# A change to a kernel

A Trainium2 kernel in raw Bass. Each change is traced through the code before it is run; then its result is given, and at the end why.

## The inputs

From the reference program:

~~~python
D_MODEL = 1024
BATCH = 1
SEQ = 512
DEPTH = 2
GRID_W = 64
CTX_LEN = 256
N_MIXERS = 2
HEAD_DIM = 64
N_Q_HEADS = D_MODEL // HEAD_DIM
N_KV_HEADS = N_Q_HEADS // 4
GQA_GROUP = N_Q_HEADS // N_KV_HEADS
Q_DIM = N_Q_HEADS * HEAD_DIM
KV_DIM = N_KV_HEADS * HEAD_DIM
WINDOW = 128
ATTN_BLOCK = 128
ROPE_THETA = 10000.0
ROPE_AXIS_DIM = HEAD_DIM // 2
CONV_WIDTH = 3
D_FF_DENSE = 2816
N_EXPERTS = 8
TOP_K = 2
D_FF_EXPERT = 3584
MOE_BLOCK = 128
LN_EPS = 1e-5
MASK_VALUE = -1e30
DEEPNORM_ALPHA = (2 * DEPTH) ** 0.25
DEEPNORM_BETA = (8 * DEPTH) ** -0.25
N_ATTN_LAYERS = (DEPTH + N_MIXERS - 1) // N_MIXERS
N_CONV_LAYERS = DEPTH // N_MIXERS
N_DENSE_LAYERS = (DEPTH + 1) // 2
N_MOE_LAYERS = DEPTH // 2
kernel_name = 'hybrid_window_gqa_shortconv_moe_dit'
_drawn_inputs = setup_inputs
def setup_inputs(seed: int = 0) -> dict:
    key = jax.random.key(seed)
    ks = jax.random.split(key, 22)
    D = D_MODEL
    def nrm(k, shape, scale):
        return jax.random.normal(k, shape, jnp.float32) * scale
    return {
        'x': nrm(ks[0], (BATCH, SEQ, D), 1.0),
        'c': nrm(ks[1], (BATCH, D), 1.0),
        'ctx': nrm(ks[2], (BATCH, CTX_LEN, D), 1.0),
        'c_ctx': nrm(ks[3], (D,), 1.0),
        'w_mod': nrm(ks[4], (DEPTH, D, 6 * D), 0.5 * D ** -0.5),
        'b_mod': nrm(ks[5], (DEPTH, 6 * D), 0.01),
        'ln_g': 1.0 + nrm(ks[6], (DEPTH, 2, D), 0.02),
        'ln_b': nrm(ks[7], (DEPTH, 2, D), 0.02),
        'attn_w_qkv': nrm(ks[8], (N_ATTN_LAYERS, D, Q_DIM + 2 * KV_DIM), D ** -0.5),
        'attn_w_o': nrm(ks[9], (N_ATTN_LAYERS, Q_DIM, D), Q_DIM ** -0.5 * DEEPNORM_BETA),
        'attn_sink': nrm(ks[10], (N_ATTN_LAYERS, N_Q_HEADS), 0.5),
        'conv_w_in': nrm(ks[11], (N_CONV_LAYERS, D, 3 * D), D ** -0.5),
        'conv_w': nrm(ks[12], (N_CONV_LAYERS, CONV_WIDTH, D), CONV_WIDTH ** -0.5),
        'conv_w_out': nrm(ks[13], (N_CONV_LAYERS, D, D), D ** -0.5 * DEEPNORM_BETA),
        'ffn_w1': nrm(ks[14], (N_DENSE_LAYERS, D, D_FF_DENSE), D ** -0.5),
        'ffn_w3': nrm(ks[15], (N_DENSE_LAYERS, D, D_FF_DENSE), D ** -0.5),
        'ffn_w2': nrm(ks[16], (N_DENSE_LAYERS, D_FF_DENSE, D), D_FF_DENSE ** -0.5 * DEEPNORM_BETA),
        'moe_router': nrm(ks[17], (N_MOE_LAYERS, D, N_EXPERTS), D ** -0.5),
        'moe_w1': nrm(ks[18], (N_MOE_LAYERS, N_EXPERTS, D, D_FF_EXPERT), D ** -0.5),
        'moe_w3': nrm(ks[19], (N_MOE_LAYERS, N_EXPERTS, D, D_FF_EXPERT), D ** -0.5),
        'moe_w2': nrm(ks[20], (N_MOE_LAYERS, N_EXPERTS, D_FF_EXPERT, D), D_FF_EXPERT ** -0.5 * DEEPNORM_BETA),
    }
def setup_inputs(seed=0):
    import zlib
    import numpy as np
    out = dict(_drawn_inputs(seed))
    spreads = {}
    factors = {'ctx': 6.689, 'c_ctx': 3.238, 'b_mod': 6.411, 'attn_sink': 64.0}
    for name, (base, spread) in spreads.items():
        noise = np.random.default_rng([zlib.crc32(name.encode()), seed]).standard_normal(out[name].shape)
        drawn = base * np.exp(spread * noise) if base else spread * noise
        out[name] = __import__('jax').numpy.asarray(drawn.astype(out[name].dtype))
    for name, factor in factors.items():
        out[name] = (out[name] * factor).astype(out[name].dtype)
    return out
~~~

## The kernel

This version passes the check below. Parts that the changes do not touch are left out, as marked.

~~~python
from contextlib import ExitStack, contextmanager
import concourse.bass as bass
from concourse import mybir
F32 = mybir.dt.float32
F32R = mybir.dt.float32r
I32 = mybir.dt.int32
U32 = mybir.dt.uint32
ALU = mybir.AluOpType
ACT = mybir.ActivationFunctionType
AX = mybir.AxisListType
P = 128
D = 1024
KD = D // P
T = 512
CTX = 256
HD = 64
NH = 16
NKV = 4
FF = 2816
NE = 8
FE = 3584
UNIT = 2048
BLK = 128
NBLK = T // BLK
WIN = 3 * BLK
NKEY = CTX + WIN
FF_PARTS = (8, 6, 8)
GROUPS = FE // 512
# ... lines 29 to 34 stand in the diff
MASKED = -1e30
DOWN6 = ([0, 1], [2, 3, 4], [5, 6, 7])
NPAIR = NBLK * NH // 2
# ... lines 38 to 44 left out
MOD_A = 8
MOD_E = 12
MOD_B = 4
# ... lines 48 to 57 left out
N_RC = 272
class Turns:
    def __init__(self):
        self.at, self.levels = {}, []
    def n(self, key):
        v = self.at.get(key, 0) + 1
        self.at[key] = v
        for i, per in self.levels:
            if per.get(key):
                v = i * per[key] + v
        return v
    def skip(self, key, k):
        self.at[key] = self.at.get(key, 0) + k
# ... lines 71 to 74 left out
    def loop(self, eng, count, per, start=0):
        before = dict(self.at)
        with eng.Fori(start, start + count) if isinstance(count, int) else eng.Fori(0, count) as i:
            self.levels.append((i - start if start else i, per))
            yield i
            self.levels.pop()
        for key in set(per) | set(self.at):
            did = self.at.get(key, 0) - before.get(key, 0)
            assert did == per.get(key, 0), (key, did, per.get(key, 0))
            if isinstance(count, int):
                self.at[key] = before.get(key, 0) + count * did
def program(nc, small, xT_in, ctxT_in, rope, maskin, rconst, lnrow, w_mod, w_pre, w_moe, out):
    with ExitStack() as ctx:
        def sem(name):
            return ctx.enter_context(nc.semaphore(name))
        base = 16512
        limit = 229344
        cur = [base]
        def put(name, shape, dt, at=None):
            size = 4
            for s in shape[1:]:
                size *= s
            off = cur[0] if at is None else at
            t = nc.alloc_sbuf_tensor_at(name, shape, dt, offset=off)
            if at is None:
                cur[0] += size
                assert cur[0] <= limit, (name, cur[0])
            else:
                assert at + size <= limit, (name, at + size)
            return t
        RAW = [put(f"raw{i}", [P, UNIT], F32) for i in range(4)]
        o_hi = cur[0]
        HI = [put(f"hi{i}", [P, UNIT], F32R) for i in range(3)]
        o_lo = cur[0]
        LO = [put(f"lo{i}", [P, UNIT], F32R) for i in range(3)]
        o_xz = cur[0]
        XZ = put("xz", [P, KD, T], F32)
        o_ah = cur[0]
        AH = put("ah", [P, KD, T], F32R)
        o_al = cur[0]
        AL = put("al", [P, KD, T], F32R)
        SMALL = put("small", [P, N_SM], F32)
        MOD = put("mod", [P, 2, 2 * 48], F32)
# ... lines 118 to 123 stand in the diff
        LSUM = put("lsum", [P, NH], F32)
        ES = put("es", [P, NH], F32)
        RS = put("rs", [P, NH], F32)
        NSINK = put("nsink", [P, NH], F32)
        CWG = put("cwg", [P, 3, 2], F32)
        cur[0] = (cur[0] + 63) // 64 * 64
        r2 = cur[0]
        Q = put("q", [P, KD, T], F32, r2)
        CX = put("cx", [P, KD, CTX], F32, r2)
        K = put("k", [P, 2, T], F32, r2 + 16384)
# ... lines 134 to 164 left out
        assert r2 + 47104 + 28672 <= limit and r2 + 45152 <= o
        HF = put("hf", [P, KD, T], F32, o_ah)
        HT = put("ht", [P, 4, D], F32, o_al)
        XTH = put("xth", [P, KD, CAP], F32R, o_xz)
        XTL = put("xtl", [P, KD, CAP], F32R, o_xz + 8192)
        XR = put("xr", [P, 4, D], F32, r2)
        RAW += [put(f"raw{i}", [P, UNIT], F32, r2 + 16384 + 8192 * (i - 4)) for i in (4, 5)]
        XG = put("xg", [P, 2, D], F32, r2 + 32768)
        HH = put("hh", [P, 2, CAP], F32R, r2 + 40960)
# ... lines 174 to 179 stand in the diff
        LOB = put("lob", [P, 2, KD, 256], F32R, o_al)
        HI5 = put("hi5", [P, UNIT], F32R, r2 + 49152)
        LO5 = put("lo5", [P, UNIT], F32R, r2 + 57344)
        RT = put("rt", [P, N_RC], F32, r2 + 45088)
        ZT = put("zt", [P, D], F32, r2 + 46176)
# ... lines 185 to 189 left out
        MSB = put("msb", [P, 2 * MOD_B, 256], F32, r2 + 50272)
        o = r2 + 65536
        LG = put("lg", [P, 4, NE], F32, o + 1088)
        MX = put("mx", [P, 4, 8], F32, o + 1216)
        IX = put("ix", [P, 4, 8], U32, o + 1344)
        IXF = put("ixf", [P, 4, 2], F32, o + 1472)
        OH = put("oh", [P, 2, 4, NE], F32, o + 1504)
        MM = put("mm", [P, 4, NE], F32, o + 1760)
        DD = put("dd", [P, 4, 4], F32, o + 1888)
# ... lines 199 to 213 stand in the diff
        YG = [[put(f"yg{i}{c}", [P, D], F32, base + 16384 + 8192 * i + 4096 * c) for c in range(2)] for i in range(2)]
        ZF = [put(f"zf{i}", [P, D], F32, base + 32768 + 4096 * i) for i in range(4)]
        BST = put("bst", [P, 2, 6], F32, base + 49152)
# ... lines 217 to 223 stand in the diff
        raw_used = [sem(f"raw_used{i}") for i in range(6)]
        hi_ready = [sem(f"hi_ready{i}") for i in range(6)]
        unit_done = [sem(f"unit_done{i}") for i in range(3)]
        pair_free = [sem(f"pair_free{i}") for i in range(3)]
        modw_in, pool_step, mod_sums = sem("w_mod_in"), sem("pool_step"), sem("mod_sums")
        mod_full, mrow_ready = sem("mod_full"), sem("mrow_ready")
        mod_free = sem("mod_free")
        silp_zero, sel_ready, alpha_done, cg_ready = map(sem, ("silp_zero", "sel_ready", "alpha_done", "cg_ready"))
        dve_step = sem("dve_step")
        silc_ready, idr_ready = sem("silc_ready"), sem("idr_ready")
        xz_ready, hf_ready = sem("xz_ready"), sem("hf_ready")
        tmp_ready, ah_ready, al_ready = map(sem, ("tmp_ready", "ah_ready", "al_ready"))
        ctx_tmp, cxh_ready, cxl_ready = map(sem, ("ctx_tmp", "cxh_ready", "cxl_ready"))
        kv_ready, rope_done = sem("kv_ready"), sem("rope_done")
        mid_done, s_full, nm_ready, pr_ready = sem("mid_scores_done"), sem("scores_full"), sem("max_ready"), sem("probs_ready")
        pt_full, pta_ready, ptd_ready, av_done = map(sem, ("pt_full", "pta_ready", "ptd_ready", "av_done"))
        sa_ready, es_ready, rs_ready, rb_full = map(sem, ("sink_arg_ready", "sink_exp_ready", "rsum_ready", "rsum_rows_full"))
        rrow_ready, nt_ready, oh_ready, ol_ready = map(sem, ("rsum_rows_ready", "attn_out_ready", "oh_ready", "ol_ready"))
        z_ready, sq_ready, stats_in, stats_full, m2_ready, var_ready, sd_ready = map(sem, (
            "z_ready", "sq_ready", "stats_in", "stats_full", "m2_ready", "var_ready", "sd_ready"))
        sg_ready, f_ready, fh_ready, fl_ready = map(sem, ("silu_ready", "f_ready", "fh_ready", "fl_ready"))
        cs_ready, yc_ready = sem("cs_ready"), sem("yc_ready")
        lg_full, mask_ready, pos_full, gate_in, gate_exp = map(sem, (
            "logits_full", "choice_ready", "pos_full", "gate_in", "gate_exp"))
        tr_full, tr_free = sem("rows_full"), sem("rows_free")
        dest_ready, routed = sem("dest_ready"), sem("routed")
        zero_ready, zeroed, scattered = sem("zero_ready"), sem("zeroed"), sem("scattered")
# ... lines 251 to 256 stand in the diff
        dg_ready, g2_full, g2_ready = sem("dg_ready"), sem("g2_full"), sem("g2_ready")
        yg_in = [sem(f"yg_in{i}") for i in range(2)]
        yg_free = sem("yg_free")
        z_part, n_ready, zg_ready, out_last = map(sem, ("z_part", "n_ready", "zg_ready", "out_last"))
        v_ready, sdf_ready, out_ready, out_done = map(sem, ("v_ready", "sdf_ready", "out_ready", "out_done"))
# ... lines 262 to 264 left out
        ident = sm("ident")
# ... lines 266 to 274 left out
        def raw8(s):
            return RAW[s][:].rearrange("p (k n) -> p k n", k=KD)
# ... lines 277 to 279 left out
        def ring_per(units):
            per = {}
            for r in SLOT[units]:
# ... lines 283 to 294 stand in the diff
        def times(per, n):
            return {k: v * n for k, v in per.items()}
        def window(b):
# ... lines 298 to 400 left out
        def attention_pe(pe):
# ... lines 402 to 404 left out
            def scores(s):
# ... lines 406 to 408 left out
                first, last = win[0] * BLK, (win[-1] + 1) * BLK
                def part(f, c, n, keys):
                    rows_ = slice(HD * f, HD * f + HD)
# ... lines 412 to 439 left out
            def row_sums(t):
                pe.wait_ge(rs_ready, t + 1)
                for q in range(2):
                    for f in range(2):
                        h = batch_cols(t).start + 2 * q + f
                        ins = pe.matmul(PSF[HD * f:HD * f + HD, ROWS_AT + q * BLK:ROWS_AT + (q + 1) * BLK],
                                        RS[:, h:h + 1].to_broadcast([P, HD]), ident, start=True, stop=True,
                                        skip_group_check=True, tile_position=(0, HD * f))
                return ins
            def turn(p, g):
# ... lines 450 to 455 left out
            def values(p, chunks):
                b, kp, n = p // 8, p % 8 // 4, n_keys(p)
                for c in chunks:
                    for f in range(2):
# ... lines 460 to 462 left out
                        ins = pe.matmul(PS[HD * f:HD * f + HD, 7, (p % 2) * BLK:(p % 2 + 1) * BLK], v,
                                        PTS[p % 2][:, n * f + c, :], start=(c == 0), stop=(c == n - 1),
                                        skip_group_check=True, tile_position=(0, HD * f))
# ... lines 466 to 500 left out
        def _(sp):
            t = Turns()
            sp.dma_start(SMALL[:], small).then_inc(small_in, 16)
            def load(slot, src):
                sp.wait_ge(raw_used[slot], t.n(("raw", slot)))
                sp.dma_start(RAW[slot][:], src).then_inc(raw_loaded[slot], 16)
# ... lines 507 to 515 left out
            sp.dma_start(COS[:], rope[:, 0:T]).then_inc(rope_in, 16)
            sp.dma_start(SIN[:], rope[:, T:2 * T]).then_inc(rope_in, 16)
# ... lines 518 to 523 left out
            for name, count, units in SEGMENTS[2:]:
                per = {k: v for k, v in ring_per(units).items() if k[0] == "raw"}
                if count > 1:
                    with t.loop(sp, count, per) as i:
                        for j, r in enumerate(SLOT[units]):
                            load(r, w_pre[bass.ds(i * units + (u0 + j), 1), :, :].rearrange("o p n -> (o p) n"))
                else:
                    for j, r in enumerate(SLOT[units]):
                        load(r, w_pre[u0 + j])
                u0 += count * units
# ... lines 534 to 564 stand in the diff
            for i in range(4):
                sp.wait_ge(out_ready, i + 1) if i < 3 else sp.wait_ge(out_last, 1)
                sp.dma_start(outv[i], ZF[i][:]).then_inc(out_done, 16)
            sp.wait_ge(out_done, 64)
        @block.gpsimd
        def _(pool):
            pool.wait_ge(ol_ready, 4 * NBLK)
            pool.dma_start(RT[:], rconst).then_inc(rc_in, 16)
            pool.wait_ge(zero_ready, 1)
            with pool.Fori(0, N_ROWS // P) as a:
                pool.dma_start(xg_d[bass.ds(a * P, P), :], ZT[:]).then_inc(zeroed, 16)
            with pool.Fori(NE * CAP // P, N_ROWS // P) as a:
                pool.dma_start(yg_d[bass.ds(a * P, P), :], ZT[:]).then_inc(zeroed, 16)
            pool.wait_ge(zeroed, 16 * (N_ROWS + MAX_OVER * CAP) // P)
# ... lines 579 to 587 left out
            for u in range(n_units):
                n, slot = u // MOD_B, u % (2 * MOD_B)
# ... lines 590 to 594 left out
                pool.tensor_tensor(MT[:], w[:, 0:4], w[:, 4:8], ALU.add).then_inc(pool_step, 1)
# ... lines 596 to 598 left out
                pool.tensor_tensor(MT[:, 0:2], MT[:, 0:2], MT[:, 2:4], ALU.add).then_inc(pool_step, 1)
                pool.wait_ge(pool_step, u * 4 + 3)
                pool.tensor_tensor(MSB[:, slot:slot + 1, :], MT[:, 0:1, :], MT[:, 1:2, :], ALU.add).then_inc(pool_step, 1)
                pool.wait_ge(pool_step, u * 4 + 4)
                pool.sem_inc(mod_sums, 1)
            pool.sem_inc(raw_used[3], 1)
            pool.wait_ge(dest_ready, 1)
            pool.wait_ge(tr_free, 4)
            for c in range(2):
                for i in range(4):
                    pool.indirect_dma_start(xg_d[:, :], bass.IndirectOffsetOnAxis(ap=DI[:, c, i:i + 1], axis=0),
                                            HT[:, i, :], None).then_inc(scattered, 16)
            pool.wait_ge(scattered, 16 * 8)
# ... lines 612 to 644 stand in the diff
                pool.wait_ge(n_ready, i + 1)
                pool.tensor_tensor(ZF[i][:], ZF[i][:], LNR[:, 0, :], ALU.mult).then_inc(zg_ready, 1)
                pool.wait_ge(zg_ready, i + 1)
                pool.tensor_tensor(ZF[i][:], ZF[i][:], LNR[:, 1, :], ALU.add).then_inc(out_ready, 1)
        @block.scalar
        def _(act):
            t = Turns()
            def full_split(r, h):
                act.wait_ge(raw_loaded[r], t.n(("raw", r)) * 16)
                act.wait_ge(unit_done[h], t.n(("hs", h)))
                act.activation(HI[h][:], RAW[r][:], ACT.Copy).then_inc(hi_ready[h], 1)
            def done(h):
                act.wait_ge(unit_done[h], t.n(("ud", h)) + 1)
            for s in raw_used:
                act.sem_inc(s, 1)
            for s in unit_done:
                act.sem_inc(s, 1)
            for s in pair_free:
# ... lines 663 to 668 stand in the diff
            act.wait_ge(silp_zero, 1)
            act.activation(SILP[:, :, 0:2], sm("cc").rearrange("p (k v) -> p k v", v=2), ACT.Silu).then_inc(silc_ready, 1)
            act.activation(IDR[:], ident, ACT.Copy).then_inc(idr_ready, 1)
            def mod_row(p):
                act.wait_ge(raw_used[2 * (p % 2) + 1], 2 + p // 2)
                act.activation(MP[p][:], PS[:, p, :], ACT.Copy).then_inc(mrow_ready, 1)
# ... lines 675 to 680 left out
            def mod_part(e):
                act.wait_ge(raw_used[3], 4 + e)
                act.wait_ge(mod_full, 1)
                act.activation(MP[e][:], PS[:, 6, :], ACT.Copy).then_inc(mrow_ready, 1)
            cnt = {"tmp": 0}
# ... lines 686 to 720 left out
            for name, count, units in SEGMENTS:
# ... lines 722 to 759 left out
                for j, h in enumerate(svs):
# ... lines 761 to 767 left out
                    if name == "kv" and j == 1:
# ... lines 769 to 774 left out
                        act.sem_inc(pair_free[2], 1)
# ... lines 776 to 784 left out
                if name == "co":
                    layer_norm(3)
                    for k in range(KD):
                        act.wait_ge(tmp_ready, cnt["tmp"] + k + 1)
                        act.activation(HF[:, k, :], XZ[:, k, :], ACT.Identity, bias=COEF[:, 3, 1, k:k + 1],
                                       scale=COEF[:, 3, 0, k:k + 1]).then_inc(hf_ready, 1)
                        act.wait_ge(hf_ready, k + 1)
                        scale_x(3, k)
# ... lines 793 to 799 stand in the diff
            high(1)
            act.wait_ge(gate_in, 1)
            act.activation(DD[:, 1, :], DD[:, 0, :], ACT.Exp).then_inc(gate_exp, 1)
            for i in range(8):
                act.wait_ge(tr_full, i + 1)
                dst = HT[:, i, :] if i < 4 else XR[:, i - 4, :]
                act.activation(dst.rearrange("p (b n) -> p b n", b=2), PS[:, 2 + 2 * (i % 2):4 + 2 * (i % 2), :],
                               ACT.Copy).then_inc(tr_free, 1)
            act.wait_ge(tr_free, 8)
            act.sem_inc(pair_free[1], 1)
            act.sem_inc(pair_free[2], 1)
            act.wait_ge(routed, 1)
            act.wait_ge(unit_done[2], t.n(("hs", 2)))
            act.preload_act_table(ACT.Silu)
            def silu(q):
                act.wait_ge(up_done[q], t.n(("up", q)))
# ... lines 816 to 821 stand in the diff
                act.wait_ge(xt_full, t.n("xt"))
                act.activation(XTH[:, 2 * q:2 * q + 2, :].rearrange("p k n -> p (k n)"), PS[:, q, :],
                               ACT.Copy).then_inc(xth_ready, 1)
            def result(r):
                act.wait_ge(y_full, r)
                act.wait_ge(ys_free, r)
                act.activation(YS[:, 0, :].rearrange("p (b n) -> p b n", b=2), PS[:, 4:6, :], ACT.Copy).then_inc(ys_a, 1)
# ... lines 829 to 852 left out
            turn = dict(RAW_TURN)
            turn.update({("up", 0): 1, ("up", 1): 1, "ht": 2})
            turn_e = times(turn, GROUPS)
            turn_e["xt"] = 4
# ... lines 857 to 860 left out
            with t.loop(act, NE - 1, turn_e) as e:
                with t.loop(act, GROUPS - 1, turn):
                    group()
                group(e + 1)
# ... lines 865 to 870 stand in the diff
                    for j in range(5):
                        high(j)
                    for i in range(4):
                        token_tiles(i)
                    with t.loop(act, GROUPS - 1, turn):
# ... lines 876 to 878 left out
            act.activation(G2R[:].rearrange("p (b n) -> p b n", b=2), PS[:, 0:2, :], ACT.Copy).then_inc(g2_ready, 1)
            for i in range(4):
                act.wait_ge(yg_in[i % 2], 32 * (i // 2 + 1))
                act.activation(ZF[i][:], YG[i % 2][0][:], ACT.Copy, scale=GA[:, 0, i:i + 1]).then_inc(z_part, 1)
# ... lines 883 to 885 left out
        def _(dve):
            t = Turns()
            def step(ins):
                ins.then_inc(dve_step, 1)
                dve.wait_ge(dve_step, t.n("step"))
# ... lines 891 to 896 left out
            def mod_batch(n):
                first = MOD_A + MOD_E + n * MOD_B
# ... lines 899 to 1011 left out
            for name, count, units in SEGMENTS:
# ... lines 1013 to 1026 left out
                elif name == "q":
                    per = dict(ringp)
                    per.update({"step": 6, "rope": 4, ("rel", id(pair_free[0])): 1, ("rel", id(pair_free[1])): 1})
                    with t.loop(dve, count, per) as i:
                        for j, h in enumerate(svs):
# ... lines 1032 to 1035 left out
                            for c in range(2):
                                dst = Q[:, bass.ds(i * 4 + (2 * j + c), 1), :].rearrange("p o n -> p (o n)")
# ... lines 1038 to 1099 left out
                else:
# ... lines 1101 to 1109 left out
                    tiles = DOWN6 if name == "dn1" else [[2 * j, 2 * j + 1] for j in range(4)]
# ... lines 1111 to 1113 left out
                    for j, h in enumerate(svs):
# ... lines 1115 to 1118 left out
                        for k in tiles[j]:
                            bank = k % 4
                            ins = residual(k, PS[:, bank, :], gate)
                            if lastpart:
# ... lines 1123 to 1125 left out
                                if k % 2:
                                    dve.sem_inc(pair_free[bank // 2], 1)
                                sums(k)
                            else:
                                step(ins)
                                if k % 2:
                                    dve.sem_inc(pair_free[bank // 2], 1)
                    if lastpart:
                        stage = {"o": 1, "dn2": 2, "co": 3}[name]
                        norm_start(stage)
                        dve.sem_inc(mod_free, 1)
# ... lines 1137 to 1140 left out
                        else:
                            for k in range(KD):
                                dve.tensor_tensor(XZ[:, k, :], XZ[:, k, :], RSTD[:], ALU.mult).then_inc(tmp_ready, 1)
# ... lines 1144 to 1150 stand in the diff
            dve.tensor_copy(LG[:, 0:2, :], PS[:, 0:2, 0:NE])
            step(dve.tensor_copy(LG[:, 2:4, :], PS[:, 6:8, 0:NE]))
            dve.sem_inc(pair_free[0], 1)
# ... lines 1154 to 1162 left out
            dve.tensor_tensor(MM[:], OH[:, 0], OH[:, 1], ALU.add).then_inc(mask_ready, 1)
            dve.tensor_tensor(DD[:, 0, :], MX[:, :, 1], MX[:, :, 0], ALU.subtract).then_inc(gate_in, 1)
            dve.wait_ge(gate_exp, 1)
            step(dve.tensor_scalar(DD[:, 2, :], DD[:, 1, :], 1.0, None, ALU.add))
            step(dve.reciprocal(GA[:, 0, :], DD[:, 2, :]))
            step(dve.tensor_tensor(GA[:, 1, :], DD[:, 1, :], GA[:, 0, :], ALU.mult))
            dve.wait_ge(pos_full, 1)
            step(dve.tensor_copy(RF[:, 0:8], PS[:, 0, 32:40]))
# ... lines 1171 to 1176 stand in the diff
                dve.tensor_tensor(PB[:, i, :], PS[:, 0, 8 * i:8 * i + 8], RT[:, 264:272], ALU.add)
                ins = dve.tensor_tensor(PT1[:, i, :], PT1[:, i, :], ADJ[:], ALU.mult)
            step(ins)
            dve.sem_inc(pair_free[0], 1)
            step(dve.tensor_tensor(PB[:], PB[:], PT1[:], ALU.add))
            for c in range(2):
                step(dve.tensor_tensor(PT1[:], OH[:, c], PB[:], ALU.mult))
                step(dve.tensor_reduce(DF[:, c, :], PT1[:], AX.X, ALU.add))
            dve.tensor_copy(DI[:], DF[:]).then_inc(dest_ready, 1)
            step(dve.tensor_copy(RF[:, 11:12], OV[:, 1, 7:8]))
# ... lines 1187 to 1193 stand in the diff
                dve.wait_ge(se_ready, t.n("se"))
                dve.tensor_tensor(HE[:], SE[:], up_view(q, 1), ALU.mult).then_inc(he_ready, 1)
            def hidden(q):
                dve.wait_ge(hh_ready, t.n("hh"))
                dve.tensor_tensor(HL[:].rearrange("p a n -> p (a n)"), PS[:, 2 * q, :],
                                  HH[:].rearrange("p a n -> p (a n)").bitcast(F32), ALU.subtract).then_inc(hl_ready, 1)
# ... lines 1200 to 1205 stand in the diff
            def result(r):
                dve.wait_ge(y_full, r)
                dve.wait_ge(ys_free, r)
                dve.tensor_copy(YS[:, 1, :].rearrange("p (b n) -> p b n", b=2), PS[:, 6:8, :]).then_inc(ys_b, 1)
# ... lines 1210 to 1234 left out
            turn = {("hs", h): 1 for _, h in WHERE.values()}
# ... lines 1236 to 1251 left out
            n_over = dve.value_load(RI[0:1, 11:12], min_val=0, max_val=MAX_OVER)
# ... lines 1253 to 1298 left out
        def _(pe):
# ... lines 1300 to 1326 left out
            def mod_unit(r, outs):
                pe.wait_ge(raw_loaded[r], t.n(("raw", r)) * 16)
                for k in range(KD):
                    j = 32 * (k % 4)
                    ins = pe.matmul(outs[j:j + 32, :], SILP[:, k, :], raw8(r)[:, k, :], start=(k < 4), stop=(k >= 4),
                                    skip_group_check=True, tile_position=(0, j))
# ... lines 1333 to 1354 left out
            def mod_cols(e):
# ... lines 1356 to 1358 left out
                for c in range(4):
                    at = 4 * e + c
                    ins = pe.matmul(PS[:, 7, at:at + 1], MP[e][:, c * P:(c + 1) * P], SEL[:, 0:1], start=True, stop=True,
                                    skip_group_check=True)
# ... lines 1363 to 1378 left out
            for name, count, units in SEGMENTS:
# ... lines 1380 to 1384 left out
                if name == "kv":
                    for r, h, j in pos:
# ... lines 1387 to 1400 left out
                        else:
                            pair(2)
                            for m in range(6):
                                bank, col = 3 + m // 2, (m % 2) * 256
# ... lines 1405 to 1480 left out
            def rows(i):
# ... lines 1482 to 1485 left out
                src = HF if i < 4 else XZ
# ... lines 1487 to 1499 left out
            for j in range(4):
                ins = pe.matmul(PS[:, 0, 32:40], ones, MM[:, j, :], start=(j == 0), stop=(j == 3),
                                skip_group_check=True)
# ... lines 1503 to 1507 left out
            def arrived(j):
                r, _ = WHERE[j]
                pe.wait_ge(raw_used[r], t.n(("raw", r)) + 1)
            def token_tiles(i):
                q = XT_ORDER[i]
                for k in (2 * q, 2 * q + 1):
                    for s in range(2):
# ... lines 1515 to 1524 stand in the diff
                    for i, k in enumerate(ks):
                        if r is not None and s == 0 and i % 2 == 0:
                            pe.wait_ge(xtl_ready, r * 4 - (3 - i // 2))
# ... lines 1528 to 1545 stand in the diff
                        for b in range(2):
                            ins = three(PS[:, 4 + 2 * s + b, :], HH[:, k, cols_], HL[:, k, cols_],
                                        hi[:, k, b * 512:(b + 1) * 512], lo[:, k, b * 512:(b + 1) * 512],
                                        first and k == 0, True)
# ... lines 1550 to 1598 stand in the diff
                                skip_group_check=True)
            ins.then_inc(g2_full, 1)
def kernel(**inputs):
# ... lines 1602 to 1619 left out
    up = np.stack([w1, w3], axis=2).reshape(FF // P, P, UNIT)
# ... lines 1621 to 1631 left out
    for name, count, units in SEGMENTS:
# ... lines 1633 to 1644 left out
    def put(name, v):
        lo, hi = SM[name]
        small[:, lo:hi] = v.reshape(P, hi - lo)
# ... lines 1648 to 1687 left out
~~~

## The check

Each version is built for the chip and then run in the instruction-level simulator with its race detector on. The run must end, and the outputs must be finite and agree with the reference within bounds. A version can fail by a data race, a semaphore race, a deadlock, NaN or inf, wrong values, a read of memory that it has not written, or a refusal by the build. The simulator fills memory that was never written with NaN and refuses most reads of bytes that still belong to an earlier tile. The race detector takes semaphore waits and drains, with what follows from them, as order. Queue order serves between TensorE's matmuls and transposes, except in the row-tile case below; on another engine it does not order a compute instruction's write after an earlier compute instruction's read, whatever the distance. It also counts as data races, when nothing orders them, two engines on one PSUM bank and 32-partition quadrant, reads included; two matmuls from different row tiles of one tiling mode into one bank and quadrant; and two Pool instructions in which different Q7 cores both read or both write the same 16 partitions, the cores being counted from each operand's start partition. A wait on an engine's compute instruction covers its earlier compute instructions. Most reads of SBUF or PSUM bytes last written under another tensor's name are refused, padding included.

## Change 1, to the kernel above

~~~diff
--- before.py
+++ after.py
@@ -29,6 +29,9 @@
 CAP = 256
 MAX_OVER = 2 * T // (CAP + 1)
 N_ROWS = (NE + MAX_OVER) * CAP
+PIECE = 32
+PIECES = 2
+N_YROWS = N_ROWS + NE * PIECES * PIECE
 ALPHA = 4 ** 0.25
 EPS = 1e-5
 SCALE = HD ** -0.5
@@ -118,6 +121,7 @@
         COEF = put("coef", [P, 4, 4, KD], F32)
         CG = put("cg", [P, KD], F32)
         SILC = put("silc", [P, KD, 2], F32)
+        o_idr = cur[0]
         IDR = put("idr", [P, P], F32R)
         NRM = put("nrm", [P, NH], F32)
         NM = put("nm", [P, NH], F32)
@@ -174,6 +178,8 @@
         HL = put("hl", [P, 2, CAP], F32R, r2 + 43008)
         SE = put("se", [P, 2, CAP], F32, r2 + 45056)
         HE = put("he", [P, 2, CAP], F32, r2 + 47104)
+        RAWP = [put("rawp0", [P, 2, KD, 256], F32, base), put("rawp1", [P, 2, KD, 256], F32, r2 + 16384)]
+        HTF = put("htf", [P, 2, PIECES * PIECE], F32, o_idr)
         HIA = put("hia", [P, 2, KD, 256], F32R, o_hi)
         LOA = put("loa", [P, 2, KD, 256], F32R, o_lo)
         HIB = put("hib", [P, 2, KD, 256], F32R, o_ah)
@@ -199,15 +205,19 @@
         PB = put("pb", [P, 4, NE], F32, o + 1952)
         PT1 = put("pt1", [P, 4, NE], F32, o + 2080)
         DF = put("df", [P, 2, 4], F32, o + 2208)
-        RF = put("rf", [P, 16], F32, o + 2240)
-        OV = put("ov", [P, 3, NE], F32, o + 2304)
-        ADJ = put("adj", [P, NE], F32, o + 2400)
+        OV = put("ov", [P, 3, NE], F32, o + 2240)
+        ADJ = put("adj", [P, NE], F32, o + 2336)
+        RF = put("rf", [P, 28], F32, o + 2368)
+        BEYOND = put("beyond", [P, 4, NE], F32, o)
+        SHIFT = put("shift", [P, 2, NE], F32, o + 128)
+        XTF = put("xtf", [P, KD, PIECES * PIECE], F32, o)
         YS = put("ys", [P, 2, D], F32, r2 + 68608)
-        o = r2 + 68000 // 32 * 32
+        o = r2 + 68096
         DI = put("di", [P, 2, 4], U32, o)
         GA = put("ga", [P, 2, 4], F32, o + 32)
-        RI = put("ri", [P, 16], I32, o + 64)
-        assert o + 128 <= limit
+        RI = put("ri", [P, 28], I32, o + 64)
+        DIY = put("diy", [P, 2, 4], U32, o + 192)
+        assert o + 224 <= r2 + 68608
         LNR = put("lnr", [P, 2, D], F32, base)
         G2R = put("g2r", [P, D], F32, base + 8192)
         DG = put("dg", [P, KD, P], F32, base + 12288)
@@ -217,7 +227,7 @@
         BAG = put("bag", [P, 4], F32, base + 49280)
         PS = ctx.enter_context(nc.psum_tensor("ps", [P, 8, 512], F32))
         xg_d = nc.dram_tensor("dispatched_x", [N_ROWS, D], F32).ap()
-        yg_d = nc.dram_tensor("expert_y", [N_ROWS, D], F32).ap()
+        yg_d = nc.dram_tensor("expert_y", [N_YROWS, D], F32).ap()
         small_in, xin, cxin, rope_in, mask_in, rc_in, lnr_in = map(sem, (
             "small_in", "x_in", "ctx_in", "rope_in", "mask_in", "routing_const_in", "lnrow_in"))
         raw_loaded = [sem(f"raw_loaded{i}") for i in range(6)]
@@ -251,6 +261,9 @@
         ht_full = sem("ht_full")
         xg_in, xt_full, xth_ready, xtl_ready = map(sem, ("xg_in", "xt_full", "xth_ready", "xtl_ready"))
         se_ready, he_ready, hh_ready, hl_ready = map(sem, ("se_ready", "he_ready", "hh_ready", "hl_ready"))
+        load_turn = sem("load_turn")
+        up_raw_free = [sem("up_first_raw_free"), sem("up_second_raw_free")]
+        down_raw_free = [sem("down_first_raw_free"), sem("down_second_raw_free")]
         up_done = [sem("up_first_done"), sem("up_second_done")]
         y_full, ys_a, ys_b, ys_free, y_out = map(sem, ("y_full", "ys_a", "ys_b", "ys_free", "y_out"))
         y_done, pool_turn = sem("expert_y_done"), sem("pool_turn")
@@ -283,12 +296,15 @@
                 for key in ("raw", "hs", "ud"):
                     per[(key, r)] = per.get((key, r), 0) + 1
             return per
-        WHERE = {0: (0, 0), 1: (1, 1), 5: (2, 5), 2: (3, 3), 3: (4, 4), 4: (5, 2)}
+        WHERE = {0: (0, 0), 1: (1, 1), 5: (2, 5), 4: (3, 2), 2: (4, 3), 3: (5, 4)}
+        RAW_OF = {0: RAWP[0][:, 0], 1: RAWP[0][:, 1], 2: RAWP[1][:, 0], 3: RAWP[1][:, 1], 4: raw8(3), 5: raw8(2)}
+        FREED = {0: up_raw_free[0], 2: up_raw_free[1], 4: down_raw_free[0], 5: down_raw_free[1]}
         HI_OF = {0: HIA[:, 0], 1: HIA[:, 1], 2: HIB[:, 0], 3: HIB[:, 1], 4: HI[2][:].rearrange("p (k n) -> p k n", k=KD),
                  5: HI5[:].rearrange("p (k n) -> p k n", k=KD)}
         LO_OF = {0: LOA[:, 0], 1: LOA[:, 1], 2: LOB[:, 0], 3: LOB[:, 1], 4: LO[2][:].rearrange("p (k n) -> p k n", k=KD),
                  5: LO5[:].rearrange("p (k n) -> p k n", k=KD)}
         RAW_TURN = {("raw", r): 1 for r in range(6)}
+        LOAD_TURN = {**RAW_TURN, **{("freed", j): 1 for j in FREED}}
         XT_ORDER = (0, 1, 3, 2)
         def up_view(q, half):
             return PS[:, 2 * q:2 * q + 2, 256 * half:256 * half + 256]
@@ -534,31 +550,38 @@
             t.skip(("raw", 3), 1)
             def unit(i):
                 return w_moe[bass.ds(i, 1), :, :].rearrange("o p n -> (o p) n") if not isinstance(i, int) else w_moe[i]
+            def expert_unit(j, src):
+                if j in FREED:
+                    sp.wait_ge(FREED[j], t.n(("freed", j)))
+                    sp.sem_inc(load_turn, 1)
+                slot = WHERE[j][0]
+                sp.wait_ge(raw_used[slot], t.n(("raw", slot)))
+                sp.dma_start(RAW_OF[j].rearrange("p k n -> p (k n)"), src).then_inc(raw_loaded[slot], 16)
             def first_units(at, units):
                 for j in units:
-                    load(WHERE[j][0], unit(at + j))
+                    expert_unit(j, unit(at + j))
             def next_units(at):
                 for j in (0, 1):
-                    load(WHERE[j][0], unit(at + (6 + j)))
-                load(WHERE[5][0], unit(at + 5))
+                    expert_unit(j, unit(at + (6 + j)))
+                expert_unit(5, unit(at + 5))
                 for j in (2, 3, 4):
-                    load(WHERE[j][0], unit(at + (6 + j)))
-            first_units(0, (0, 1, 2))
+                    expert_unit(j, unit(at + (6 + j)))
+            first_units(0, (0, 1, 4))
             sp.wait_ge(stats_in, 3)
-            first_units(0, (3, 4))
+            first_units(0, (2, 3))
             sp.wait_ge(routed, 1)
             sp.wait_ge(xg_in, 16)
-            with t.loop(sp, NE * GROUPS - 1, RAW_TURN) as g:
+            with t.loop(sp, NE * GROUPS - 1, LOAD_TURN) as g:
                 next_units(g * 6)
-            load(WHERE[5][0], unit((NE * GROUPS - 1) * 6 + 5))
+            expert_unit(5, unit((NE * GROUPS - 1) * 6 + 5))
             n_over = sp.value_load(RI[0:1, 11:12], min_val=0, max_val=MAX_OVER)
             with sp.If(n_over > 0):
-                with t.loop(sp, n_over, times(RAW_TURN, GROUPS)) as x:
+                with t.loop(sp, n_over, times(LOAD_TURN, GROUPS)) as x:
                     e = sp.value_load(RI[0:1, bass.ds(x + 8, 1)], min_val=0, max_val=NE - 1)
                     first_units(e * (6 * GROUPS), (0, 1, 2, 3, 4))
-                    with t.loop(sp, GROUPS - 1, RAW_TURN) as g:
+                    with t.loop(sp, GROUPS - 1, LOAD_TURN) as g:
                         next_units(e * (6 * GROUPS) + g * 6)
-                    load(WHERE[5][0], unit(e * (6 * GROUPS) + (6 * GROUPS - 1)))
+                    expert_unit(5, unit(e * (6 * GROUPS) + (6 * GROUPS - 1)))
             sp.wait_ge(y_done, 1)
             sp.dma_start(LNR[:], lnrow.rearrange("p (a n) -> p a n", a=2)).then_inc(lnr_in, 16)
             outv = out[0].rearrange("(t p) d -> t p d", p=P)
@@ -612,33 +635,40 @@
             def rows(buf, i):
                 at = slice(i * CAP, (i + 1) * CAP) if isinstance(i, int) else bass.ds(i * CAP, CAP)
                 return buf[at, :].rearrange("(s p) n -> p s n", p=P)
-            def store(i, n):
+            def store(i, n, landed, pieces):
                 pool.wait_ge(ys_a, n + 1)
                 pool.wait_ge(ys_b, n + 1)
                 pool.sem_inc(pool_turn, 1)
                 pool.dma_start(rows(yg_d, i), YS[:]).then_inc(y_out, 16)
-                pool.wait_ge(y_out, n * 16)
+                if pieces:
+                    at = i * (PIECES * PIECE) + N_ROWS
+                    for c in range(4):
+                        dst = yg_d[bass.ds(at, PIECES * PIECE), c * 256:(c + 1) * 256]
+                        pool.dma_start(dst.rearrange("(a p) n -> p a n", a=PIECES),
+                                       YS[c * PIECE:(c + 1) * PIECE, 1, 0:512].rearrange("p (a n) -> p a n", a=PIECES)
+                                       ).then_inc(y_out, 16)
+                pool.wait_ge(y_out, landed)
                 pool.sem_inc(ys_free, 1)
             pool.wait_ge(routed, 1)
             pool.dma_start(XG[:], rows(xg_d, 0)).then_inc(xg_in, 16)
-            with pool.Fori(0, NE - 1) as e:
+            with pool.Fori(0, NE) as e:
                 pool.wait_ge(xt_full, e * 4 + 4)
                 pool.sem_inc(pool_turn, 1)
                 pool.dma_start(XG[:], rows(xg_d, e + 1)).then_inc(xg_in, 16)
-                store(e, e + 1)
-            store(NE - 1, NE)
+                store(e, e + 1, e * 80 + 80, True)
             n_over = pool.value_load(RI[0:1, 11:12], min_val=0, max_val=MAX_OVER)
             with pool.If(n_over > 0):
+                pool.wait_ge(xt_full, NE * 4 + 4)
                 with pool.Fori(0, n_over) as x:
                     pool.dma_start(XG[:], rows(xg_d, x + NE)).then_inc(xg_in, 16)
-                    store(x + NE, x + (NE + 1))
+                    store(x + NE, x + (NE + 1), x * 16 + (NE * 80 + 16), False)
             pool.sem_inc(y_done, 1)
             for i in range(4):
                 if i >= 2:
                     pool.wait_ge(yg_free, i - 1)
                 for c in range(2):
                     pool.indirect_dma_start(YG[i % 2][c][:, :], None, yg_d[:, :],
-                                            bass.IndirectOffsetOnAxis(ap=DI[:, c, i:i + 1], axis=0)
+                                            bass.IndirectOffsetOnAxis(ap=DIY[:, c, i:i + 1], axis=0)
                                             ).then_inc(yg_in[i % 2], 16)
             pool.wait_ge(lnr_in, 16)
             for i in range(3):
@@ -663,6 +693,8 @@
                 act.sem_inc(s, 1)
             act.sem_inc(mod_free, 1)
             act.sem_inc(ys_free, 1)
+            for s in up_raw_free + down_raw_free:
+                act.sem_inc(s, 1)
             act.sem_inc(ys_a, 1)
             act.wait_ge(small_in, 16)
             act.activation(SILC[:].rearrange("p k v -> p (k v)"), sm("cc"), ACT.Silu)
@@ -793,7 +825,7 @@
             def high(j):
                 r, h = WHERE[j]
                 act.wait_ge(raw_loaded[r], t.n(("raw", r)) * 16)
-                act.activation(HI_OF[j], raw8(r), ACT.Copy).then_inc(hi_ready[h], 1)
+                act.activation(HI_OF[j], RAW_OF[j], ACT.Copy).then_inc(hi_ready[h], 1)
             act.wait_ge(unit_done[0], t.n(("hs", 0)))
             high(0)
             act.wait_ge(unit_done[1], t.n(("hs", 1)))
@@ -816,6 +848,8 @@
                 act.activation(SE[:], up_view(q, 0), ACT.Silu).then_inc(se_ready, 1)
             def hidden(q):
                 act.wait_ge(ht_full, t.n("ht"))
+                act.activation(HTF[:], PS[:, 2 * q, :].rearrange("p (k n) -> p k n", k=2)[:, :, P:P + PIECES * PIECE],
+                               ACT.Copy)
                 act.activation(HH[:].rearrange("p a n -> p (a n)"), PS[:, 2 * q, :], ACT.Copy).then_inc(hh_ready, 1)
             def token_tiles(i):
                 q = XT_ORDER[i]
@@ -865,6 +899,7 @@
             with t.loop(act, GROUPS - 1, turn):
                 group()
             last_group(NE)
+            t.skip("xt", 4)
             n_over = act.value_load(RI[0:1, 11:12], min_val=0, max_val=MAX_OVER)
             with act.If(n_over > 0):
                 with t.loop(act, n_over, turn_e) as x:
@@ -1144,7 +1179,7 @@
             def low_part(j):
                 r, h = WHERE[j]
                 dve.wait_ge(hi_ready[h], t.n(("hs", h)))
-                dve.tensor_tensor(LO_OF[j], raw8(r), HI_OF[j].bitcast(F32), ALU.subtract).then_inc(raw_used[r], 1)
+                dve.tensor_tensor(LO_OF[j], RAW_OF[j], HI_OF[j].bitcast(F32), ALU.subtract).then_inc(raw_used[r], 1)
             low_part(0)
             low_part(1)
             dve.wait_ge(lg_full, 1)
@@ -1171,6 +1206,7 @@
             step(dve.tensor_scalar(OV[:, 0, :], RF[:, 0:8], float(CAP), None, ALU.is_gt))
             step(dve.tensor_tensor_scan(OV[:, 1, :], RT[:, 0:8], OV[:, 0, :], 0.0, ALU.mult, ALU.add))
             step(dve.tensor_scalar(ADJ[:], OV[:, 1, :], float(CAP), float((NE - 2) * CAP), ALU.mult, ALU.add))
+            dve.tensor_scalar(BEYOND[:].rearrange("p t e -> p (t e)"), PS[:, 0, 0:32], float(P), None, ALU.is_ge)
             dve.tensor_scalar(PT1[:].rearrange("p t e -> p (t e)"), PS[:, 0, 0:32], float(CAP), None, ALU.is_ge)
             step(dve.tensor_tensor(ADJ[:], ADJ[:], RT[:, 264:272], ALU.subtract))
             for i in range(4):
@@ -1187,7 +1223,24 @@
             for x in range(MAX_OVER):
                 step(dve.tensor_scalar(OV[:, 2, :], OV[:, 1, :], float(x), None, ALU.is_le))
                 step(dve.tensor_reduce(RF[:, 8 + x:9 + x], OV[:, 2, :], AX.X, ALU.add))
-            step(dve.tensor_copy(RI[:, 0:12], RF[:, 0:12]))
+            cnt = RF[:, 0:8]
+            for i, low_end in enumerate((P, P + PIECE)):
+                step(dve.tensor_scalar(SHIFT[:, 0, :], cnt, float(low_end), None, ALU.is_gt))
+                step(dve.tensor_scalar(SHIFT[:, 1, :], cnt, float(low_end + PIECE), None, ALU.is_le))
+                step(dve.tensor_tensor(RF[:, 12 + 8 * i:20 + 8 * i], SHIFT[:, 0, :], SHIFT[:, 1, :], ALU.mult))
+            step(dve.tensor_copy(RI[:], RF[:]))
+            step(dve.tensor_tensor(SHIFT[:, 0, :], RF[:, 12:20], RF[:, 20:28], ALU.add))
+            step(dve.tensor_scalar(SHIFT[:, 1, :], RT[:, 264:272], PIECES * PIECE / CAP - 1.0, float(N_ROWS - P),
+                                   ALU.mult, ALU.add))
+            step(dve.tensor_tensor(SHIFT[:, 0, :], SHIFT[:, 0, :], SHIFT[:, 1, :], ALU.mult))
+            for i in range(4):
+                ins = dve.tensor_tensor(BEYOND[:, i, :], BEYOND[:, i, :], SHIFT[:, 0, :], ALU.mult)
+            step(ins)
+            step(dve.tensor_tensor(PB[:], PB[:], BEYOND[:], ALU.add))
+            for c in range(2):
+                step(dve.tensor_tensor(PT1[:], OH[:, c], PB[:], ALU.mult))
+                step(dve.tensor_reduce(DF[:, c, :], PT1[:], AX.X, ALU.add))
+            step(dve.tensor_copy(DIY[:], DF[:]))
             dve.wait_ge(tr_free, 8)
             dve.sem_inc(routed, 1)
             def gated(q):
@@ -1200,6 +1253,8 @@
             def token_tiles(i):
                 q = XT_ORDER[i]
                 dve.wait_ge(xth_ready, t.n("xth"))
+                dve.tensor_copy(XTF[:, 2 * q:2 * q + 2, :],
+                                PS[:, q, :].rearrange("p (k n) -> p k n", k=2)[:, :, P:P + PIECES * PIECE])
                 dve.tensor_tensor(XTL[:, 2 * q:2 * q + 2, :].rearrange("p k n -> p (k n)"), PS[:, q, :],
                                   XTH[:, 2 * q:2 * q + 2, :].rearrange("p k n -> p (k n)").bitcast(F32),
                                   ALU.subtract).then_inc(xtl_ready, 1)
@@ -1515,10 +1570,24 @@
                         ins = pe.transpose(PS[:, q, (k % 2) * CAP + s * P:(k % 2) * CAP + (s + 1) * P],
                                            XG[:, s, k * P:(k + 1) * P], ident)
                 ins.then_inc(xt_full, 1)
-            def up(q, tiles, r=None):
+            def up(q, tiles, pieces, r=None, whole=0):
                 for j in (2 * q, 2 * q + 1):
                     arrived(j)
+                if whole and not pieces:
+                    pe.sem_inc(up_raw_free[q], whole)
                 hi, lo = ((HIA, LOA), (HIB, LOB))[q]
+                if pieces and r is not None:
+                    pe.wait_ge(xtl_ready, r * 4)
+                for a in range(pieces):
+                    outs = PS[:, 2 * q + 1, :].rearrange("p (h n) -> p h n", h=2)[:, :, 64 * a:64 * a + 64]
+                    for k in range(KD):
+                        for c in range(4):
+                            at = slice(c * PIECE, (c + 1) * PIECE)
+                            ins = pe.matmul(outs[at], XTF[:, k, a * PIECE:(a + 1) * PIECE],
+                                            RAWP[q][:, :, k, 64 * c:64 * c + 64], start=(k == 0), stop=(k == KD - 1),
+                                            skip_group_check=True, tile_position=(0, c * PIECE))
+                if pieces:
+                    ins.then_inc(up_raw_free[q], 1)
                 ks = [k for i in XT_ORDER for k in (2 * i, 2 * i + 1)] if r is not None else list(range(KD))
                 for s in range(tiles):
                     cols_ = slice(s * P, (s + 1) * P)
@@ -1528,18 +1597,37 @@
                         ins = three(PS[:, 2 * q + s, :], XTH[:, k, cols_], XTL[:, k, cols_],
                                     hi[:, :, k, :], lo[:, :, k, :], i == 0, i == KD - 1)
                 ins.then_inc(up_done[q], 1)
-            def turn_hidden(q, tiles):
+            def turn_hidden(q, tiles, pieces):
                 pe.wait_ge(he_ready, t.n("he"))
+                for a in range(pieces):
+                    for c in range(4):
+                        to = slice(64 * (c % 2), 64 * (c % 2) + 64)
+                        col = (c // 2) * CAP + P + a * PIECE
+                        pe.matmul(PS[to, 2 * q, col:col + PIECE], HE[:, 1, 64 * a:64 * a + 64],
+                                  ident[:, c * PIECE:(c + 1) * PIECE], start=True, stop=True, skip_group_check=True,
+                                  tile_position=(0, 64 * (c % 2)))
                 for k in range(2):
                     for s in range(tiles):
                         ins = pe.transpose(PS[:, 2 * q, k * CAP + s * P:k * CAP + (s + 1) * P],
                                            HE[:, s, k * P:(k + 1) * P], ident)
                 ins.then_inc(ht_full, 1)
-            def down(q, tiles, first=False):
+            def down(q, tiles, pieces, first=False, whole=0):
                 arrived(4 + q)
+                if whole and not pieces:
+                    pe.sem_inc(down_raw_free[q], whole)
                 pe.wait_ge(hl_ready, t.n("hl"))
                 hi = (HI[2], HI5)[q][:].rearrange("p (k n) -> p k n", k=2)
                 lo = (LO[2], LO5)[q][:].rearrange("p (k n) -> p k n", k=2)
+                raw = RAW[WHERE[4 + q][0]][:].rearrange("p (k n) -> p k n", k=2)
+                for a in range(pieces):
+                    for k in range(2):
+                        for c in range(4):
+                            at = slice(c * PIECE, (c + 1) * PIECE)
+                            ins = pe.matmul(PS[at, 6, 256 * a:256 * a + 256], HTF[:, k, a * PIECE:(a + 1) * PIECE],
+                                            raw[:, k, 256 * c:256 * c + 256], start=(first and a == 0 and k == 0),
+                                            stop=True, skip_group_check=True, tile_position=(0, c * PIECE))
+                if pieces:
+                    ins.then_inc(down_raw_free[q], 1)
                 for k in range(2):
                     for s in range(tiles):
                         cols_ = slice(s * P, (s + 1) * P)
@@ -1550,49 +1638,61 @@
                 return ins
             turn = {("raw", r): 1 for r in range(6)}
             turn.update({"he": 2, "hl": 2})
-            def expert(tiles, r, more):
-                up(0, tiles, r)
-                turn_hidden(0, tiles)
-                up(1, tiles)
+            def expert(tiles, pieces, r, following=True):
+                rows_ = (tiles, pieces)
+                up(0, *rows_, r, whole=GROUPS)
+                turn_hidden(0, *rows_)
+                up(1, *rows_, whole=GROUPS)
                 pe.wait_ge(ys_a, r)
                 pe.wait_ge(ys_b, r)
-                down(0, tiles, True)
-                turn_hidden(1, tiles)
-                with t.loop(pe, GROUPS - 1, turn):
-                    up(0, tiles)
-                    down(1, tiles)
-                    turn_hidden(0, tiles)
-                    up(1, tiles)
-                    down(0, tiles)
-                    turn_hidden(1, tiles)
-                if more:
+                down(0, *rows_, True, whole=GROUPS)
+                turn_hidden(1, *rows_)
+                up(0, *rows_)
+                down(1, *rows_, whole=GROUPS)
+                turn_hidden(0, *rows_)
+                up(1, *rows_)
+                down(0, *rows_)
+                turn_hidden(1, *rows_)
+                with t.loop(pe, GROUPS - 2, turn):
+                    up(0, *rows_)
+                    down(1, *rows_)
+                    turn_hidden(0, *rows_)
+                    up(1, *rows_)
+                    down(0, *rows_)
+                    turn_hidden(1, *rows_)
+                if following:
                     pe.wait_ge(xg_in, r * 16 + 16)
                     for i in range(3):
                         token_tiles(i)
-                down(1, tiles).then_inc(y_full, 1)
-                if more:
+                down(1, *rows_).then_inc(y_full, 1)
+                if following:
                     token_tiles(3)
-            def either(e, r, more):
-                count = pe.value_load(RI[0:1, bass.ds(e, 1)], min_val=0, max_val=T)
-                saved = dict(t.at)
-                with pe.If(count < P + 1):
-                    expert(1, r, more)
-                t.at = saved
-                with pe.If(count > P):
-                    expert(2, r, more)
             pe.wait_ge(xg_in, 16)
             for i in range(4):
                 token_tiles(i)
-            with t.loop(pe, NE - 1, times(turn, GROUPS)) as e:
-                either(e, e + 1, True)
-            either(NE - 1, NE, False)
+            with t.loop(pe, NE, times(turn, GROUPS)) as e:
+                count = pe.value_load(RI[0:1, bass.ds(e, 1)], min_val=0, max_val=T)
+                one_piece = pe.value_load(RI[0:1, bass.ds(e + 12, 1)], min_val=0, max_val=1)
+                two_pieces = pe.value_load(RI[0:1, bass.ds(e + 20, 1)], min_val=0, max_val=1)
+                saved = dict(t.at)
+                with pe.If(count < P + 1):
+                    expert(1, 0, e + 1)
+                t.at = dict(saved)
+                with pe.If(one_piece > 0):
+                    expert(1, 1, e + 1)
+                t.at = dict(saved)
+                with pe.If(two_pieces > 0):
+                    expert(1, 2, e + 1)
+                t.at = dict(saved)
+                with pe.If(count > P + PIECES * PIECE):
+                    expert(2, 0, e + 1)
             n_over = pe.value_load(RI[0:1, 11:12], min_val=0, max_val=MAX_OVER)
             with pe.If(n_over > 0):
                 with t.loop(pe, n_over, times(turn, GROUPS)) as x:
-                    pe.wait_ge(xg_in, x * 16 + 16 * (NE + 1))
+                    pe.wait_ge(xg_in, x * 16 + 16 * (NE + 2))
                     for i in range(4):
                         token_tiles(i)
-                    expert(2, x + (NE + 1), False)
+                    expert(2, 0, x + (NE + 1), False)
             pe.wait_ge(dg_ready, 1)
             for k in range(KD):
                 ins = pe.matmul(PS[:, k // 4, (k % 4) * P:(k % 4 + 1) * P], mean_w, DG[:, k, :], start=True, stop=True,
~~~

### Trace

1. The hunks in order.
- Constants: `PIECE = 32`, `PIECES = 2`, and `N_YROWS` gives 64 more rows per expert.
- SBUF names: HTF over IDR, RAWP over raw0/1 and raw4/5, BEYOND/SHIFT/XTF at r2+65536, RF and RI grown to 28, and DIY added.
- DRAM: `yg_d` grows. Semaphores: `load_turn`, `up_raw_free[2]`, `down_raw_free[2]`.
- `WHERE` moves unit 4 to raw slot 3, unit 2 to slot 4 and unit 3 to slot 5.
- SP: `expert_unit` adds a FREED wait.
- Pool: four more DMAs per store, the loop runs NE trips, and the gather uses DIY.
- ACT: initial increments, the HTF copy, `t.skip("xt", 4)`.
- DVE: the shift computation and the XTF copy.
- PE: pieces in up, turn_hidden and down. There are four cases per expert and a following token transpose for r=8 too.

2. Bytes. OV is at o+2240 (96), ADJ at o+2336 (32), and RF at o+2368 (112) ends at o+2480 = r2+68016. DI starts at r2+68096. RI at +64 takes 112 and ends at +176. DIY is at +192..224, ending at r2+68320, below YS at 68608. XTF takes 8·64·4 = 2048 bytes, o..o+2048, over BEYOND, SHIFT, LG, MX, IX, IXF, OH, MM, DD and the first 96 bytes of PB. HTF is 512 bytes, exactly IDR. What formerly lay in o..o+1088 is in left-out lines, so nothing is claimed there. YS keeps its place and size.

3. Routing arithmetic. PB is pos + 256e, so `RT[:, 264:272]` is 256e. SHIFT[1] = 256e·(64/256−1) + N_ROWS−128 = N_ROWS−128−192e. Adding it gives N_ROWS + 64e + (pos−128), which matches the store's `at = i * (PIECES * PIECE) + N_ROWS`. The flags are 128<count≤160 and 160<count≤192, in RF 12:20 and 20:28. PE reads e+12 and e+20. The four cases (≤128, ≤160, ≤192, >192) are disjoint and complete. For a flagged expert the overflow addend is zero, as count<256. RF columns 0..27 are all written before `tensor_copy(RI[:], RF[:])`: 0:8, then 8, 9, 10 (MAX_OVER = 1024//257 = 3), 11, and 12:28. Each dependent pair has a `step`. The unstepped BEYOND write is followed by stepped instructions. DF is rewritten after the DI copy, which later steps cover.

4. Is XTF written over live data? PE's read of MM is closed by `dve.wait_ge(pos_full, 1)`. ACT's read of DD is closed by `gate_exp`. PB's last reads precede `step(dve.tensor_copy(DIY[:], DF[:]))`. The routing tensors are closed.

5. Up pieces. For c, the output partitions are 32c..32c+31, columns 256h+64a+n, from features 64c+n. Row tile is 0 throughout, with column tile 32c. `start=(k == 0)` clears quadrant c of bank 2q+1 only. At a=1 it clears bits of the finished a=0 sums, whose data stay. Could bank 1 or 3 still be read? For r given, `pe.wait_ge(xtl_ready, r * 4)` means all four token tiles have been read. In later groups the preceding turn_hidden waited on `he_ready`, after both ACT's SE and DVE's HE. XTF is written before the instruction that raises `xtl_ready`, so that wait covers it. XTF's next overwrite needs the next `xt_full`, which PE raises after its last up. Closed.

6. turn_hidden. out[n, token] = HE[32c+token, 64a+n], at partitions 64(c%2)+n, column (c//2)·256+128+32a. Feature 64c+n is k=c//2, partition 64(c%2)+n, so it is right. The columns are disjoint from the s=0 transposes, and nothing accumulates there. With a single piece the columns from +32 hold finite leftovers of up in bank 2q, and only HTF columns that are not multiplied receive them. HTF is rewritten after the next `ht_full`. PE order is th0, up1, down0, th1, up0, down1, th0, so each down's HTF read precedes the next ht_full. Its arrival is covered by hh_ready, then hl_ready.

7. Down pieces. The output is bank 6, quadrant c, columns 256a. Only a=0, k=0 of the first group has start. By the Trainium skill's PSUM page it clears the whole bank in that quadrant, so a=1, k=0 without start overwrites, and later calls add. With tiles=1 the split products use banks 4 and 5 only. DVE's read of bank 6 for the previous expert is closed by `pe.wait_ge(ys_b, r)`. The store takes YS[32c.., 1, (a n)] to rows a·32+p, columns 256c, which agrees. Unused second-piece rows are written with stale finite numbers and never gathered.

8. Raw release. Loads of unit 0: load 1 waits 1 (ACT's increment), and load 2 waits 2, met by group 0's piece matmuls. In an expert without pieces, 7 come at once: 1+7 = 8 suffices for the load of the next expert's group 0, while load 9 waits 9. Could the sequencer's `pe.sem_inc(up_raw_free[q], whole)` overtake the previous expert's last matmul increment? It stands after `arrived(j)`, which needs DVE's low part of a unit whose DMA waited for exactly that increment. The same holds for units 2, 4 and 5. Units 1 and 3 have no FREED entry, but SP issues them after 0 and 2, whose waits cover both halves of RAWP. Closed.

9. Does SP's order hang? The trip is 0', 1', 5, 2', 3', 4'. 0' needs up0 of the current group, with units 0 and 1 already there. 5 needs the earlier down1, which PE reaches after that up0 with its own unit 5 loaded. 2' needs up1 and 4' needs down0, both on loaded units. At g=1, units 0,1 of g2 wait up0(g1), 5 of g1 waits down1(g0), and 4 of g2 waits down0(g1). No release needs a later load. The ACT and DVE group bodies are left out, but HI buffer reuse must follow the split matmuls, which come after the piece release.

10. Counts in PE. raw per expert is 1+1+5 = 7, with slot 2 as 1+5+1. hl is 1+2+10+1 = 14 and he is 14. These match `times(turn, GROUPS)`. `t.at = dict(saved)` restores for each case. SP's overflow loop gives 1+6 for units 0..4 and 6+1 for unit 5.

11. Ninth token transposes. Pool's trip e=7 loads xg block 8, which exists (11 blocks, zeroed or scattered), raising xg_in to 144; PE waits 8·16+16 = 144. The tiles write banks 0, 1, 3, then 2 after down(1). Banks 0 and 1 were consumed before down0, bank 3 by the he wait, and bank 2 by down(1)'s hl wait. ACT and DVE do not read them. xt_full becomes 36, and ACT's skip moves its next wait to 37. xtl_ready stays 32, and overflow x=0 raises it to 36 = 9·4. Pool waits xt_full 36 before reloading XG; PE then waits xg_in 160, equal to 16·10. All counts agree.

12. Stores. y_out rises 16+4·16 = 80 per expert, and `e * 80 + 80` is the full sum. Overflow waits 656 + 16x. YS is released only then. The gather follows and DIY precedes `routed`. The late LNR DMA over RAWP[0] waits `y_done`, after all piece reads.

13. Names. DMA, ACT, DVE and PE all use RAWP for units 0..3 and RAW for 4 and 5. Slot 3's early load is now unit 4, and ACT reads it through RAW_OF[4] = raw8(3). New matmuls are F32 by F32 on SBUF with PSUM output. HTF and XTF copies from PSUM are ACT and DVE, both legal. Whether anything later reads IDR is not shown; the printed later matmuls use `ident` and `mean_w`.

14. No fault is found. The riskiest new access is PE reading raw weights while SP refills the slot, closed by `sp.wait_ge(FREED[j], ...)` together with the `arrived` before each bulk release. Remaining doubt lies in the left-out group bodies and the former owner of o..o+1088. The forecast is a pass.

Verdict before the run: it passes the check (chance of passing: 83 in 100).

### Result

The version passed the check. It also gave the right result on a Trainium2 chip.

## Why change 1 passed

A near version failed with a semaphore race:

~~~text
SemaphoreRace: SP (I-461) waits for semaphore $208 down_second_raw_free >= 15, which can be met by PE (I-8732) (incremented it to 15) and also by PE (I-9383) (incremented it to 22): on hardware the wait may pass after either.
~~~

From that version to this one (the hunks that bear on the fault; one other is left out):

~~~diff
--- before.py
+++ after.py
@@ -1573,7 +1571,9 @@
                                            XG[:, s, k * P:(k + 1) * P], ident)
                 ins.then_inc(xt_full, 1)
-            def up(q, tiles, pieces, r=None):
+            def up(q, tiles, pieces, r=None, whole=0):
                 for j in (2 * q, 2 * q + 1):
                     arrived(j)
+                if whole and not pieces:
+                    pe.sem_inc(up_raw_free[q], whole)
                 hi, lo = ((HIA, LOA), (HIB, LOB))[q]
                 if pieces and r is not None:
@@ -1612,6 +1612,8 @@
                                            HE[:, s, k * P:(k + 1) * P], ident)
                 ins.then_inc(ht_full, 1)
-            def down(q, tiles, pieces, first=False):
+            def down(q, tiles, pieces, first=False, whole=0):
                 arrived(4 + q)
+                if whole and not pieces:
+                    pe.sem_inc(down_raw_free[q], whole)
                 pe.wait_ge(hl_ready, t.n("hl"))
                 hi = (HI[2], HI5)[q][:].rearrange("p (k n) -> p k n", k=2)
@@ -1639,15 +1641,18 @@
             def expert(tiles, pieces, r, following=True):
                 rows_ = (tiles, pieces)
-                if not pieces:
-                    for s in up_raw_free + down_raw_free:
-                        pe.sem_inc(s, GROUPS)
-                up(0, *rows_, r)
+                up(0, *rows_, r, whole=GROUPS)
+                turn_hidden(0, *rows_)
+                up(1, *rows_, whole=GROUPS)
+                pe.wait_ge(ys_a, r)
+                pe.wait_ge(ys_b, r)
+                down(0, *rows_, True, whole=GROUPS)
+                turn_hidden(1, *rows_)
+                up(0, *rows_)
+                down(1, *rows_, whole=GROUPS)
                 turn_hidden(0, *rows_)
                 up(1, *rows_)
-                pe.wait_ge(ys_a, r)
-                pe.wait_ge(ys_b, r)
-                down(0, *rows_, True)
+                down(0, *rows_)
                 turn_hidden(1, *rows_)
-                with t.loop(pe, GROUPS - 1, turn):
+                with t.loop(pe, GROUPS - 2, turn):
                     up(0, *rows_)
                     down(1, *rows_)
~~~

The easiest place to break was the bulk release of raw slots in an expert without pieces. PE adds GROUPS = 7 at once, by `pe.sem_inc(down_raw_free[q], whole)`, to a semaphore that SP compares with exact counts.

In the near version all four increments stood at the start of `expert`. `down_second_raw_free` starts at 1. Each expert adds 7 in all, at once or one by one, so experts 0, 1 and 2 make it 8, 15 and 22. SP's wait for 15 guards load 15 of unit 5, the one for expert 2's first group. PE needs only load 14 to finish expert 1, so it could add the next 7 before SP passed the wait, and the report means that this increment was not ordered after the one to 15 either. The message names both increments, to 15 and to 22.

Now the increment follows `arrived(4 + q)` in the expert's first `down(1)`, peeled out of the loop, which therefore runs `GROUPS - 2` trips. That arrival needs DVE's low part of unit 5, hence load 15, hence SP's wait for 15. `up` is arranged alike through `arrived(j)`.

The rule is that an increment which a wait did not count, and which could meet that wait in place of one that it counted, must be ordered after the wait or after the increments that the wait counted; it races when it is ordered after neither.

The trace in hindsight. The forecast was right. Step 8 decided it: the bulk increment stands after `arrived(j)`, which implies that SP's earlier exact wait has passed. Its counts 1 + 7 = 8 and the next wait of 9 recount correctly.

Step 6 is false in "only HTF columns that are not multiplied receive them". `hidden` also copies the whole bank `PS[:, 2 * q, :]` into HH, and DVE forms HL from it. With `tiles` = 1 those columns are not multiplied either.

Steps 2, 9 and 13 left doubts on omitted lines: the former owner of `o`..`o+1088`, the ACT and DVE group bodies, and later reads of IDR. The result shows no failure from any of them in this run.

To carry over. When single increments on a slot-release semaphore become one bulk increment, check that it is ordered after the increments that each earlier wait counts, or that it follows something that proves the waiter has passed every lower count, for instance the arrival of the load that the last such wait guards.
